# A change to a kernel

A Trainium2 kernel in raw Bass. Each change is traced through the code before it is run; then its result is given, and at the end why.

## The inputs

From the reference program:

~~~python
D_MODEL = 1024
BATCH = 1
SEQ = 256
DEPTH = 1
DEC_BATCH = 8
DEC_SEQ = 1
PAST_LEN = 1024
PAGE_SIZE = 128
HEAD_DIM = 64
NSA_HEADS = 8
NSA_GROUPS = 2
NSA_HPG = NSA_HEADS // NSA_GROUPS
CMP_BLK = 32
CMP_STRIDE = 16
SEL_BLK = 64
N_SEL = 16
WINDOW = 512
MOBA_HEADS = 8
MOBA_BLK = 256
MOBA_TOPK = 3
N_BUCKETS = 32
MAX_DISTANCE = 1024
PEER_HEADS = 8
PEER_N_KEYS = 128
PEER_HALF = 128
PEER_TOPK = 16
N_EXPERTS = PEER_N_KEYS * PEER_N_KEYS
NSA_QB = 64
MOBA_QB = 16
PEER_BLK = 256
DN_ALPHA = (2 * DEPTH) ** 0.25
DN_BETA = (8 * DEPTH) ** -0.25
LN_EPS = 1e-5
NEG = -1e30
SPLIT_SIZES = (NSA_HEADS * HEAD_DIM, 4 * NSA_GROUPS * HEAD_DIM, 2 * NSA_GROUPS * HEAD_DIM,
               3 * NSA_HEADS, MOBA_HEADS * HEAD_DIM, 2 * MOBA_HEADS * HEAD_DIM, 2 * D_MODEL)
N_IN = sum(SPLIT_SIZES)
kernel_name = 'hybrid_nsa_moba_peer_step'
_drawn_inputs = setup_inputs
def setup_inputs(seed: int = 0) -> dict:
    key = jax.random.key(seed)
    ks = jax.random.split(key, 24)
    f32 = jnp.float32
    n_pages = PAST_LEN // PAGE_SIZE
    n_pool = (DEC_BATCH * n_pages * 5) // 4
    win_len = min(WINDOW, PAST_LEN)
    def nrm(k, shape, scale):
        return jax.random.normal(k, shape, f32) * scale
    page_table = jax.random.permutation(ks[5], n_pool)[:DEC_BATCH * n_pages].reshape(DEC_BATCH, n_pages).astype(jnp.int32)
    return {
        'x_prompt': nrm(ks[0], (BATCH, SEQ, D_MODEL), 1.0),
        'x_sample': nrm(ks[1], (DEC_BATCH, DEC_SEQ, D_MODEL), 1.0),
        'cache_nsa': nrm(ks[2], (DEPTH, n_pool, PAGE_SIZE, 4, NSA_GROUPS, HEAD_DIM), 1.0),
        'cache_moba': nrm(ks[3], (DEPTH, n_pool, PAGE_SIZE, 2, MOBA_HEADS, HEAD_DIM), 1.0),
        'state_nsa_win': nrm(ks[4], (DEPTH, DEC_BATCH, win_len, 2, NSA_GROUPS, HEAD_DIM), 1.0),
        'page_table': page_table,
        'w_in': nrm(ks[6], (DEPTH, D_MODEL, N_IN), D_MODEL ** -0.5),
        'nsa_cmp_pe': nrm(ks[7], (DEPTH, 2, CMP_BLK, HEAD_DIM), 0.02),
        'nsa_cmp_w': nrm(ks[8], (DEPTH, 2, CMP_BLK, HEAD_DIM, HEAD_DIM), (CMP_BLK * HEAD_DIM) ** -0.5),
        'w_branch_a': nrm(ks[9], (DEPTH, NSA_HEADS * HEAD_DIM, D_MODEL), (NSA_HEADS * HEAD_DIM) ** -0.5),
        'w_branch_b': nrm(ks[10], (DEPTH, MOBA_HEADS * HEAD_DIM, D_MODEL), (MOBA_HEADS * HEAD_DIM) ** -0.5),
        'w_out': nrm(ks[11], (DEPTH, D_MODEL, D_MODEL), DN_BETA * D_MODEL ** -0.5),
        'ln1_g': 1.0 + nrm(ks[12], (DEPTH, D_MODEL), 0.02),
        'ln1_b': nrm(ks[13], (DEPTH, D_MODEL), 0.02),
        'peer_wq': nrm(ks[14], (DEPTH, D_MODEL, PEER_HEADS * 2 * PEER_HALF), D_MODEL ** -0.5),
        'peer_keys': nrm(ks[15], (DEPTH, PEER_HEADS, 2, PEER_N_KEYS, PEER_HALF), PEER_HALF ** -0.5),
        'peer_u': nrm(ks[16], (DEPTH, N_EXPERTS, D_MODEL), D_MODEL ** -0.5),
        'peer_v': nrm(ks[17], (DEPTH, N_EXPERTS, D_MODEL), DN_BETA),
        'ln2_g': 1.0 + nrm(ks[18], (DEPTH, D_MODEL), 0.02),
        'ln2_b': nrm(ks[19], (DEPTH, D_MODEL), 0.02),
        'rel_bias': nrm(ks[20], (N_BUCKETS, NSA_HEADS + MOBA_HEADS), 0.5),
    }
def setup_inputs(seed=0):
    import zlib
    import numpy as np
    out = dict(_drawn_inputs(seed))
    spreads = {}
    factors = {'nsa_cmp_pe': 3.829, 'ln2_g': 2.91, 'ln2_b': 2.842}
    for name, (base, spread) in spreads.items():
        noise = np.random.default_rng([zlib.crc32(name.encode()), seed]).standard_normal(out[name].shape)
        drawn = base * np.exp(spread * noise) if base else spread * noise
        out[name] = jnp.asarray(drawn.astype(out[name].dtype))
    for name, factor in factors.items():
        out[name] = (out[name] * factor).astype(out[name].dtype)
    return out
~~~

## The kernel

This version passes the check below. Parts that the changes do not touch are left out, as marked.

~~~python
import math
from contextlib import ExitStack
import concourse.bass as bass
from concourse import mybir
F32 = mybir.dt.float32
U32 = mybir.dt.uint32
I32 = mybir.dt.int32
ALU = mybir.AluOpType
ACT = mybir.ActivationFunctionType
AXX = mybir.AxisListType.X
P = 128
D = 1024
KD = D // P
TP = 256
NB = 8
T = TP + NB
HD = 64
# ... lines 18 to 27 left out
ROWS = NB * 8
TOPK = 16
NH = 8
# ... lines 31 to 35 left out
W_MRG = W_CONV + 2
W_BRANCH = W_MRG + 16
W_OUT = W_BRANCH + 8
W_Q = W_OUT + 8
NW = W_Q + 16
RING = 8
# ... lines 42 to 53 stand in the diff
C_HM = C_MASKC + 2
C_GSUM = C_HM + 8
C_SELB = C_GSUM + ROWS
C_IDX = C_SELB + 8
C_DIAG = C_IDX + 16
# ... lines 59 to 63 left out
C_KRED = C_B24 + 3
NCONST = C_KRED + 8
def ring_slots():
    slots, before, loads, last, count = [], [], [], {}, {}
    for n in range(NW):
        slot = n % RING if n < W_MRG else (n - W_MRG) % PGRING if n < W_BRANCH else (n - W_BRANCH + PGRING) % RING
        if n >= W_BRANCH and n - W_BRANCH < RING and slot >= PGRING:
            last[slot] = None
        slots.append(slot)
        before.append(last.get(slot))
        last[slot] = n
        count[slot] = count.get(slot, 0) + 1
        loads.append(count[slot])
# ... lines 77 to 83 stand in the diff
    def __call__(self, ins):
        self.off += 1
        ins.then_inc(self.sem, 1)
        self.eng.wait_ge(self.sem, self.base + self.off)
    def loose(self, ins):
        self.off += 1
        ins.then_inc(self.sem, 1)
    def settle(self):
        self.eng.wait_ge(self.sem, self.base + self.off)
    def enter(self, i, per, first=0):
        self.start, self.per = self.base + self.off, per
        self.base, self.off = i * per + (self.start - first * per), 0
    def leave(self, turns):
        assert self.off == self.per, (self.off, self.per)
        self.base, self.off = 0, self.start + turns * self.per
def hybrid_layer(nc, a):
    ctx = ExitStack()
    with ctx:
        def sb(name, shape, dt=F32):
            return ctx.enter_context(nc.sbuf_tensor(name, shape, dt))
        def sem(name):
            return ctx.enter_context(nc.semaphore(name))
        cst = sb("cst", [P, NCONST])
        x_n = sb("x_n", [P, 3, D])
# ... lines 108 to 111 left out
        big = sb("big", [P, 16384])
        pg_r = sb("pg_r", [P, NPG * PGW])
        ps = ctx.enter_context(nc.psum_tensor("ps", [P, 8, 512], F32))
# ... lines 115 to 177 left out
        scores = feat_r[:, 0:6144]
        keysT = feat_r[:, 6144:8192].rearrange("p (n k) -> p n k", n=16)
        h_rep = feat_r[:, 8192:9216]
        kv_flat = kv_n[:, :, :, :].rearrange("p t n c -> p (t n c)")
        diag = kv_flat[:, 0:2048].rearrange("p (g s k) -> p g s k", g=GROUPS, s=UNROLL)
        qT2 = kv_flat[:, 2048:2048 + 2 * T].rearrange("p (r t) -> p r t", r=2)
        rest = kv_flat[:, 2576:2832].rearrange("p (c k) -> p c k", c=2)
        cand = kv_flat[:, 2832:3088]
        oneh = kv_flat[:, 3088:3344]
        val = kv_flat[:, 3344:3376].rearrange("p (c k) -> p c k", c=2)
        idu = kv_flat[:, 3376:3408].bitcast(U32).rearrange("p (c k) -> p c k", c=2)
        idf = kv_flat[:, 3408:3440].rearrange("p (c k) -> p c k", c=2)
        fpos = kv_flat[:, 3440:3456].bitcast(U32)
        fi = kv_flat[:, 3456:3472].bitcast(U32)
        fif = kv_flat[:, 3472:3488]
        ea = kv_flat[:, 3488:3504]
        eb = kv_flat[:, 3504:3520]
        best = kv_flat[:, 3520:3552].rearrange("p (c k) -> p c k", c=2)
        bexp = kv_flat[:, 3552:3584].rearrange("p (c k) -> p c k", c=2)
        gsum = sb("gsum", [P, 2])
        nbest = sb("nbest", [P, 2])
        alpha_id = qa_r[:, 0:P]
# ... lines 200 to 218 stand in the diff
        w_used = sem("w_used")
        brev_mm, brev_sb, bscr_out, bias_in = (
            sem(n) for n in ("brev_mm", "brev_sb", "bscr_out", "bias_in"))
        proj_sb, gates_sb = sem("proj_sb"), sem("gates_sb")
        kvt_mm, kvt_v, kvt_a = sem("kvt_mm"), sem("kvt_v"), sem("kvt_a")
        ct_in, kcx_sb, comp_sb, vct_mm, vct_sb = (
            sem(n) for n in ("ct_in", "kcx_sb", "comp_sb", "vct_mm", "vct_sb"))
        qza_sb, qzb_sb, qk_mm, s_sb_, mx_sb, exp_sb, tp_mm, pt_v, pt_a, pv_mm, o_sb = (
            sem(n) for n in ("qza_sb", "qzb_sb", "qk_mm", "s_sb", "mx_sb", "exp_sb", "tp_mm", "pt_v", "pt_a", "pv_mm", "o_sb"))
        qz_zero = sem("qz_zero")
        oT_mm, oT_v = sem("oT_mm"), sem("oT_v")
        winpg_in = sem("winpg_in")
        kv_in = [sem("kv_in0"), sem("kv_in1")]
        kv_used = [sem("kv_used0"), sem("kv_used1")]
        vp_in, vp_used, vd_used = ([sem(f"{nm}{q}") for q in range(4)] for nm in ("vp_in", "vp_used", "vd_used"))
        biasd_mm, biasd_sb, qbd_sb, ez_sb, sd_mm = (
            sem(n) for n in ("biasd_mm", "biasd_sb", "qbd_sb", "ez_sb", "sd_mm"))
        dmax_sb, dexp_sb, imp_rd, imp_mm, pd_sb, pdt_mm, pdt_sb, pnew_mm, pnz_sb = (
            sem(n) for n in ("dmax_sb", "dexp_sb", "imp_rd", "imp_mm", "pd_sb", "pdt_mm", "pdt_sb", "pnew_mm", "pnz_sb"))
        od_mm, od_sb, oc_mm, oTd_sb = (sem(n) for n in ("od_mm", "od_sb", "oc_mm", "oTd_sb"))
        m_sb, mix_sb, ln_in, h_sb, hT_mm, hT_sb = (
            sem(n) for n in ("m_sb", "mix_sb", "ln_in", "h_sb", "hT_mm", "hT_sb"))
        keys_in, q_sb, sc_mm, sc_sb = (sem(n) for n in ("keys_in", "q_sb", "sc_mm", "sc_sb"))
# ... lines 242 to 250 stand in the diff
        mgate_sb, mixt_mm, mixt_sb, kev_sb = (sem(n) for n in ("mgate_sb", "mixt_mm", "mixt_sb", "kev_sb"))
        MRG_BANK = [(3, 4)[i % 2] if i < 8 else i % 2 for i in range(16)]
        EXP_AFTER = (1, 2, 2, 2)
        out_w, out_kv, out_y = sem("out_w"), sem("out_kv"), sem("out_y")
        dve_own, pool_own, act_own = sem("dve_own"), sem("pool_own"), sem("act_own")
# ... lines 256 to 260 left out
        def load_values(eng, places, go):
            for half in range(2):
                eng.wait_ge(kv_used[half], NB)
            with eng.Fori(0, NB) as b:
                for q in places:
                    page = [eng.value_load(ptab[0:1, bass.ds(b * NPG + (2 * q + g), 1)], min_val=0, max_val=79) for g in range(2)]
                    eng.wait_ge(vd_used[q], b + 1)
                    eng.sem_inc(go, 1)
                    eng.wait_ge(vp_used[q], b + 1)
                    eng.sem_inc(go, 1)
                    for g in range(2):
                        eng.dma_start(pages[:, 2 * q + g:2 * q + g + 1, :],
                                      a["pack_kv"][1, bass.ds(page[g], 1), :, :].rearrange("a p c -> p a c")).then_inc(vp_in[q], 16)
        @block.sync
        def _(sp):
# ... lines 276 to 280 left out
            sp.dma_start(cst[:, :], a["consts"]).then_inc(cst_in, 16)
# ... lines 282 to 298 left out
            def load_chunk(which, b, first_page, buf, uses):
                if uses is not None:
                    sp.wait_ge(kv_used[buf], uses)
                for g in range(4):
                    page = sp.value_load(ptab[0:1, bass.ds(b * NPG + (first_page + g), 1)], min_val=0, max_val=79)
                    sp.dma_start(pages[:, buf * 4 + g:buf * 4 + g + 1, :],
                                 a["pack_kv"][which, bass.ds(page, 1), :, :].rearrange("a p c -> p a c")).then_inc(kv_in[buf], 16)
# ... lines 306 to 325 left out
            sp.dma_start(x_n[:, 0:2, :], a["x_prompt"].rearrange("(t p) d -> p t d", p=P)).then_inc(x_in, 16)
            sp.dma_start(x_n[0:NB, 2, :], a["x_sample"]).then_inc(x_in, 16)
            for i, nm in enumerate(("ln1_g", "ln1_b", "ln2_g", "ln2_b")):
                sp.wait_ge(w_used, W_BRANCH)
                sp.dma_start(ln_rows[:, i, :], a[nm].broadcast_to([P, D])).then_inc(ln_in, 16)
# ... lines 331 to 334 left out
            sp.dma_start(keysT, a["keysT"]).then_inc(keys_in, 16)
            for n in range(W_Q, NW):
                weight(n)
            sp.wait_ge(h_sb, 3)
# ... lines 339 to 355 stand in the diff
            sp.dma_start(a["y_sample"], x_n[0:NB, 2, :]).then_inc(out_y, 16)
            sp.wait_ge(out_y, 48)
            sp.wait_ge(out_w, 16)
            sp.wait_ge(out_kv, 16 * 9)
        @block.gpsimd
        def _(pool):
# ... lines 362 to 364 left out
            with pool.Fori(0, NB * NPG) as g:
                page = pool.value_load(ptab[0:1, bass.ds(g, 1)], min_val=0, max_val=79)
                pool.dma_start(big[:, :].rearrange("p (g k) -> p g k", k=2 * PAGE)[:, bass.ds(g, 1), :],
                               a["pack_cmp"][bass.ds(page, 1), :, :].rearrange("a p k -> p a k")).then_inc(ct_in, 16)
            pool.wait_ge(brev_sb, 1)
            pool.dma_start(bias_scr, brev[:, :].unsqueeze(1).broadcast_to([16, P, 384])).then_inc(bscr_out, 16)
# ... lines 371 to 380 left out
            def stage_q(j, first):
                for m, tile in ((0, T_QA), (1, T_QB)):
# ... lines 383 to 385 left out
                    for r in range(2):
                        pool.tensor_copy(qz[r * HD:(r + 1) * HD, m:m + 1, r, :],
                                         feat[r * HD:(r + 1) * HD, bass.ds(j + tile, 1), 0:TP]).then_inc(done, 1)
# ... lines 389 to 396 left out
            for r in range(2):
                rows = slice(r * HD, (r + 1) * HD)
                for j in range(NPAIR):
                    st = j * 66 + r
                    own(pool.tensor_scalar(qm[rows, st:st + 264 * 7 + 1:264], feat[rows, T_QB + j, TP:T], SCALE, None, ALU.mult))
                    st = j + 4 * r
                    own(pool.tensor_scalar(qa_r[rows, st:st + 72 * 7 + 1:72], feat[rows, T_QA + j, TP:T], SCALE, None, ALU.mult))
            own.settle()
            pool.engine_nop().then_inc(qbd_sb, 1)
# ... lines 406 to 449 stand in the diff
            nc.scalar.copy(brev[:, :], ps[0:16, 0, 0:384]).then_inc(brev_sb, 1)
            act.sem_inc(proj_sb, 2)
            with act.Fori(0, T_MRG // 2) as i:
                for j in range(2):
                    act.wait_ge(w_used, i * 2 + (j + 1))
                    nc.scalar.copy(feat[:, bass.ds(i * 2 + j, 1), :], ps[:, j:j + 1, 0:T]).then_inc(proj_sb, 1)
# ... lines 456 to 465 left out
            for g in range(1, 12, 2):
                act.wait_ge(kvt_mm, g + 1)
                n = 4 if g % 4 < 3 else 2
                src = ps[:, 2 + g % 2, 0:n * P].rearrange("p (n c) -> p n c", c=P)
                dst = (kv_n[:, g // 4, (g % 4) * 4:(g % 4) * 4 + n, :] if g < 8
                       else smp_n[:, (g % 4) * 4:(g % 4) * 4 + n, :])
                nc.scalar.copy(dst, src if g < 8 else src[0:NB]).then_inc(kvt_a, 1)
# ... lines 473 to 482 left out
            for c in range(2):
                act.wait_ge(w_used, W_CONV + c + 1)
                for g in range(2):
                    src, dst = slice((1 - g) * HD, (2 - g) * HD), slice(g * HD, (g + 1) * HD)
                    lo = 1 - g
                    nc.scalar.copy(other_p[dst, c, :], ps[src, 1 + c, 18 * g + lo:18 * g + lo + 17]).then_inc(csh_sb, 1)
                    nc.scalar.copy(other[dst, c, :, :], ps[src, 4 + 2 * c + g, :].rearrange("p (b n) -> p b n", b=NB)[:, :, lo:lo + NCMP_D]
                                   ).then_inc(csh_sb, 1)
            def exps(u, s):
                act.wait_ge(mx_sb, u + 1)
                w = NCMP_P if s == 0 else None
                for t in range(2):
                    for r in range(2):
# ... lines 496 to 501 left out
                        nc.scalar.activation(v, v, ACT.Exp, bias=small[:, 8 * (s % 2) + i:8 * (s % 2) + i + 1],
                                             accum_out=small[:, 8 * (s % 2) + 4 + i:8 * (s % 2) + 5 + i]).then_inc(exp_sb, 1)
            def turn(u, s):
# ... lines 505 to 525 left out
            for i, v in enumerate((pc, pm, psl, pw)):
# ... lines 527 to 530 left out
                nc.scalar.activation(v, v, ACT.Exp, bias=small[0:ROWS, 32 + i:33 + i],
                                     accum_out=small[0:ROWS, 36 + i:37 + i]).then_inc(dexp_sb, 1)
# ... lines 533 to 553 left out
            for tt in (0, 2):
                act.wait_ge(hT_mm, tt + 1)
                r = P if tt < 2 else NB
                for k in range(KD):
                    nc.scalar.activation(xT[:, k, tt * P:tt * P + r], ps[:, (2, 4, 6)[tt] + k // 4, (k % 4) * P:(k % 4) * P + r], ACT.Identity,
                                         bias=lnT[:, 1, k:k + 1], scale=lnT[:, 0, k:k + 1]).then_inc(hT_sb, 1)
# ... lines 560 to 563 left out
                nc.scalar.copy(qT2[:, n % 2, :], ps[:, n % 2, 0:T]).then_inc(q_sb, 1)
            def keep_scores(n):
                act.wait_ge(sc_mm, n + 1)
                nc.scalar.copy(scores.rearrange("p (t n k) -> p t n k", t=3, n=16)[:, 0:2, n, :],
# ... lines 568 to 579 stand in the diff
                act.wait_ge(gel_sb, g + 1)
                for s in range(UNROLL):
                    own.loose(nc.scalar.activation(wts[:, q, s:s + 1], weight_of(s), ACT.Copy, scale=gel[:, q, s:s + 1]))
                own.settle()
                for s in range(UNROLL):
                    out, src = (diag[:, q, s, 0:NB], cst[:, C_KRED:C_KRED + NB]) if sample else (diag[:, q, s, :], ident)
# ... lines 586 to 598 stand in the diff
                    own.enter(h, GROUPS * UNROLL, lo)
                    for q in range(GROUPS):
                        head_group(tt, h, q)
                own.leave(hi - lo)
# ... lines 603 to 606 left out
            for n in range(2, AHEAD):
                query(n)
                if n > 2:
# ... lines 610 to 617 stand in the diff
            heads(0, 3, 7)
            for q in range(GROUPS):
                head_group(0, 7, q)
            for q in range(GROUPS):
                head_group(1, 0, q)
            deviation(0)
            heads(1, 1, 7)
# ... lines 625 to 632 stand in the diff
        def _(pe):
            mm, tp = nc.tensor.matmul, nc.tensor.transpose
            pe.wait_ge(tab_in, 32)
# ... lines 636 to 693 left out
            def scores(u, j, s):
# ... lines 695 to 744 left out
            def decode_scores(c):
                half, b = divmod(c, NB)
# ... lines 747 to 895 left out
            def key_scores(n):
                pe.wait_ge(q_sb, n + 1)
                if n >= 2:
                    pe.wait_ge(sc_sb, 2 * (n - 1))
# ... lines 900 to 911 left out
            def residual(tt):
                for c in range(2):
                    if tt < 2:
                        mm(ps[:, 4 + 2 * tt + c, :], alpha_id, x_n[:, tt, c * 512:(c + 1) * 512], start=True, stop=False)
                    else:
# ... lines 917 to 931 stand in the diff
            key_scores(0)
            key_scores(1)
            for n in range(2, AHEAD):
                query(n)
                if n > 2:
                    key_scores(n - 1)
# ... lines 938 to 945 stand in the diff
                    key_scores(AHEAD + g - 1)
            pe.wait_ge(q_sb, 16)
            residual(2)
            for tt, first in ((0, 3), (1, 0)):
                with pe.Fori(first, 7) as h:
                    for q in range(GROUPS):
# ... lines 952 to 958 stand in the diff
            own = Chain(dve, dve_own)
            v = nc.vector
            TT, TS, STT = v.tensor_tensor, v.tensor_scalar, v.scalar_tensor_tensor
            for q in range(4):
                dve.sem_inc(vd_used[q], 1)
                dve.sem_inc(vp_used[q], 1)
            own.loose(v.memset(ez[:, :, :], 0.0))
            dve.wait_ge(bscr_out, 16)
            for g in range(0, 12, 2):
                dve.wait_ge(kvt_mm, g + 1)
                n = 4
                src = ps[:, 2 + g % 2, 0:n * P].rearrange("p (n c) -> p n c", c=P)
                dst = (kv_n[:, g // 4, (g % 4) * 4:(g % 4) * 4 + n, :] if g < 8 else smp_n[:, (g % 4) * 4:(g % 4) * 4 + n, :])
                v.tensor_copy(dst, src if g < 8 else src[0:NB]).then_inc(kvt_v, 1)
# ... lines 973 to 992 left out
            for c in range(2):
                dve.wait_ge(csh_sb, 4 * (c + 1))
                half = [slice(g * HD, (g + 1) * HD) for g in range(2)]
# ... lines 996 to 998 left out
                for g in range(2):
                    dst = (kc_dk[:, :], vc_dT)[c].rearrange("p (b n) -> p b n", b=NB)
                    STT(dst[half[g]], ps[half[g], 4 + 2 * c + g, :].rearrange("p (b n) -> p b n", b=NB)[:, :, g:g + NCMP_D],
                        kc_p[half[g], c, 16:17], other[half[g], c, :, :], ALU.add, ALU.add).then_inc(comp_sb, 1)
# ... lines 1003 to 1011 left out
            def add_bias(u, j, s):
# ... lines 1013 to 1017 left out
                if s == 0:
# ... lines 1019 to 1023 left out
                    v.tensor_reduce(mx, buf[:, 0:60].rearrange("p (i n) -> p i n", i=4), AXX, ALU.max, negate=True).then_inc(mx_sb, 1)
                    v.engine_nop().then_inc(s_sb_, 1)
                else:
# ... lines 1027 to 1034 left out
                    v.tensor_reduce(mx[:, 0:2], buf[:, 512:768].rearrange("p (i n) -> p i n", i=2), AXX, ALU.max, negate=True).then_inc(mx_sb, 1)
                    v.engine_nop().then_inc(s_sb_, 1)
            def weigh(u, j, s):
# ... lines 1038 to 1057 left out
                src = ps[:, 4, 0:256].rearrange("p (t r d) -> p t r d", t=2, r=2)
# ... lines 1059 to 1157 left out
            TT(pnz[:, :, :], sm[0:NB, 96:120].unsqueeze(1).broadcast_to([NB, NB, 24]),
               cst[0:NB, C_DIAG:C_DIAG + 8].unsqueeze(2).broadcast_to([NB, NB, 24]), ALU.mult).then_inc(pnz_sb, 1)
            first_head = PE_COLS // HD
            def weigh_pages(b):
                for half in range(2):
                    for q in (2 * half, 2 * half + 1):
                        dve.wait_ge(vp_in[q], 32 * (b + 1))
                        TT(vprod[:, 2 * (q % 2):2 * (q % 2) + 2, :].rearrange("p g (h d) -> p g h d", d=HD),
                           pages[:, 2 * q:2 * q + 2, PE_COLS:512].rearrange("p g (h d) -> p g h d", d=HD),
                           pTm[:, 2 * q:2 * q + 2, b * 8 + first_head:b * 8 + 8].unsqueeze(3).broadcast_to([P, 2, 8 - first_head, HD]),
                           ALU.mult).then_inc(vd_used[q], 1)
# ... lines 1169 to 1177 left out
            def own_columns(b):
# ... lines 1179 to 1182 left out
                TT(sel_m[:, b % 2, :], ps[0:NB, 4 + 2 * (b % 2), :], cst[0:NB, C_MM:C_MM + 512], ALU.mult).then_inc(od_sb, 1)
# ... lines 1184 to 1190 left out
            for n in range(8):
# ... lines 1192 to 1196 left out
                TT(mT[:, n, :], mT[:, n, :], mtmp[:, 0:T], ALU.add).then_inc(m_sb, 1)
# ... lines 1198 to 1204 left out
            for n in range(8):
# ... lines 1206 to 1208 left out
                STT(x_n[0:NB, 2, cols], x_n[0:NB, 2, cols], ALPHA, ps[0:NB, 2 + n % 2, 2 * P:3 * P], ALU.mult, ALU.add).then_inc(mix_sb, 1)
# ... lines 1210 to 1217 left out
            TS(dev1[:, 1, :], mean_var[:, :, 1], EPS, None, ALU.add).then_inc(var_sb, 1)
            dve.wait_ge(std_sb, 1)
            own(v.reciprocal(dev1[:, 1, :], dev1[:, 0, :]))
            for tt in range(3):
                r = P if tt < 2 else NB
                TS(x_n[0:r, tt, :], x_n[0:r, tt, :], mean_var[0:r, tt, 0:1], dev1[0:r, 1, tt:tt + 1], ALU.subtract, ALU.mult).then_inc(nrm_sb, 1)
            dve.wait_ge(ln_in, 80)
            dve.wait_ge(hT_mm, 2)
            for k in range(KD):
                TS(xT[:, k, P:TP], ps[:, 4 + k // 4, (k % 4) * P:(k % 4 + 1) * P], lnT[:, 0, k:k + 1], lnT[:, 1, k:k + 1], ALU.mult, ALU.add).then_inc(hT_sb, 1)
# ... lines 1228 to 1243 left out
            def layer_norm(tt, g, done, src=None):
                r = P if tt < 2 else NB
                xr = x_n[0:r, tt, :]
                src = xr if src is None else src
                own.loose(v.bn_stats(stats[0:r, 0:6], src[:, 0:512]))
                own.loose(v.bn_stats(stats[0:r, 6:12], src[:, 512:1024]))
                own.settle()
                own(v.bn_aggr(stats[0:r, 12:14], stats[0:r, 0:12].rearrange("p (a b) -> p a b", a=2)))
                TS(stats[0:r, 14:15], stats[0:r, 13:14], EPS, None, ALU.add).then_inc(var_sb, 1)
                dve.wait_ge(std_sb, norms[0] + 1)
                norms[0] += 1
                own(v.reciprocal(stats[0:r, 14:15], stats[0:r, 15:16]))
# ... lines 1256 to 1267 stand in the diff
                    own.settle()
                    carry()
# ... lines 1270 to 1312 stand in the diff
                dve.sem_inc(nm_sb, 1)
            def dot(g, q, turn, hrow):
# ... lines 1315 to 1363 stand in the diff
    "y_prompt": (TP, D), "y_sample": (NB, D), "nsa_prompt": (TP, 512), "moba_prompt": (TP, 1024),
    "win_prompt": (TP, 256), "nsa_sample": (NB, 512), "moba_sample": (NB, 1024), "win_sample": (NB, 512, 256),
}
OUT_NAMES = list(OUT_SHAPES)
# ... lines 1368 to 1372 left out
def shape_constants(np):
    def one_hot(dist):
        flat = np.asarray(dist).reshape(-1)
        oh = np.zeros((33, flat.size), np.float32)
        rows = np.where(flat < 0, 32, bucket(np, np.maximum(flat, 0)))
        oh[rows, np.arange(flat.size)] = 1.0
# ... lines 1379 to 1402 left out
def kernel(**inputs):
# ... lines 1404 to 1437 left out
    tab_ext = np.concatenate([rb_p, np.full((1, 16), NEG, np.float32)], axis=0)
    tab_dec = np.stack([np.tile(rb[:, 0:8], (1, NB)), np.tile(rb[:, 8:16], (1, NB))], axis=1)
    onehot, consts = shape_constants(np)
    keysT = i["peer_keys"][0].reshape(16, P, P).transpose(2, 0, 1)
    arrays = {
        "tab_ext": tab_ext, "tab_dec": tab_dec, "onehot": onehot, "consts": consts,
        "xT": x_all.T.reshape(KD, P, T).transpose(1, 0, 2).reshape(P, KD * T),
        "x_prompt": i["x_prompt"][0], "x_sample": i["x_sample"][:, 0], "wall": wall,
        "win_state": win.reshape(NB, 512, 256), "page_table": i["page_table"].reshape(1, NB * NPG),
        "pack_cmp": pack_cmp, "pack_kv": np.stack([pack_k, pack_v]), "win_kT": win_kT, "win_vr": win_vr,
# ... lines 1448 to 1454 stand in the diff
    for name, v in arrays.items():
        v = np.ascontiguousarray(v)
        feeds[name] = v
        aps[name] = nc.dram_tensor(name, v.shape, mybir.dt.from_np(v.dtype), kind="ExternalInput").ap()
    for name, shape in OUT_SHAPES.items():
        aps[name] = nc.dram_tensor(name, shape, F32, kind="ExternalOutput").ap()
    hybrid_layer(nc, aps)
    r = run(nc, [feeds], core_ids=[0]).results[0]
    return (
        r["y_prompt"].reshape(1, TP, D), r["y_sample"].reshape(NB, 1, D),
# ... lines 1465 to 1468 left out
~~~

## The check

Each version is built for the chip and then run in the instruction-level simulator with its race detector on. The run must end, and the outputs must be finite and agree with the reference within bounds. A version can fail by a data race, a semaphore race, a deadlock, NaN or inf, wrong values, a read of memory that it has not written, or a refusal by the build. The simulator fills memory that was never written with NaN and refuses most reads of bytes that still belong to an earlier tile.

## Change 1, to the kernel above

~~~diff
--- before.py
+++ after.py
@@ -42,12 +42,14 @@
 PGRING = 3
 PGW = 640
 PE_COLS = 1 * P
-UNROLL = 4
-GROUPS = 4
+UNROLL = 2
+GROUPS = 8
 HEAD_T = 2
+SLOTS = 8
+TURN_G = SLOTS // UNROLL
 TURN0 = (0, P // 8, P // 4)
 TURNS = P // 4 + 1
-AHEAD = 16 + 2 - 3 * GROUPS
+AHEAD = 16 + 2 - 3 * 4
 C_ID = 0
 C_ONE = C_ID + P
 C_MASKC = C_ONE + P
@@ -77,7 +79,11 @@
     return slots, before, loads
 W_SLOT, W_BEFORE, W_LOADS = ring_slots()
 def found(tt, h):
-    return h + 1 if tt == 0 else h * 2 + (NH + 1)
+    if tt == 0:
+        return h + 1
+    return NH + 1 if isinstance(h, int) and h == 0 else h + (NH + 2)
+FOUND_S = NH + 2
+ROWS_S = NB * NH
 class Chain:
     def __init__(self, eng, sem):
         self.eng, self.sem, self.base, self.off = eng, sem, 0, 0
@@ -200,19 +206,18 @@
         ln_rows = pg_r[:, 0:4096].rearrange("p (n d) -> p n d", n=4)
         gk = sb("gk", [P, 3, P])
         eidx = sb("eidx", [P, 3, P], U32)
-        idx_u = sb("idx_u", [P, 2, UNROLL], U32)
-        idx_v = sb("idx_v", [P, 2, UNROLL], U32)
+        idx_r = sb("idx_r", [P, 2, SLOTS], U32)
         dots = sb("dots", [P, GROUPS, UNROLL])
         gel = sb("gel", [P, GROUPS, UNROLL])
         wts = sb("wts", [P, GROUPS, UNROLL])
         gk_s = sb("gk_s", [P, 8])
         eidx_s = sb("eidx_s", [P, 8], U32)
-        u_rows = big[:, 0:8192].rearrange("p (s d) -> p s d", s=8)
-        v_rows = big[:, 8192:16384].rearrange("p (s d) -> p s d", s=8)
+        uv_rows = big[:, :].rearrange("p (s c) -> p s c", s=SLOTS)
         bias_scr = nc.dram_tensor("bias_scr", (16, P, 384), F32).ap()
         h_scr = nc.dram_tensor("h_scr", (NB, D), F32).ap()
         g_scr = nc.dram_tensor("g_scr", (NB, P), F32).ap()
         e_scr = nc.dram_tensor("e_scr", (NB, P), U32).ap()
+        s_scr = nc.dram_tensor("s_scr", (NB, NH * 256), F32).ap()
         cst_in, tab_in, oh_in, pt_in, xT_in, x_in = (sem(n) for n in ("cst_in", "tab_in", "oh_in", "pt_in", "xT_in", "x_in"))
         pe_in = sem("pe_in")
         w_in = [sem(f"w_in{i}") for i in range(RING)]
@@ -242,9 +247,9 @@
         fsub_sb, gexp_sb, e_sb, hs_out, gs_out, es_out, hrep_in, gks_in, eis_in = (
             sem(n) for n in ("fsub_sb", "gexp_sb", "e_sb", "hs_out", "gs_out", "es_out", "hrep_in", "gks_in", "eis_in"))
         idx_st, idx_go = sem("idx_st"), sem("idx_go")
-        u_in = [sem(f"u_in{i}") for i in range(8)]
-        v_in = [sem(f"v_in{i}") for i in range(8)]
-        u_used, v_used, gel_sb = sem("u_used"), sem("v_used"), sem("gel_sb")
+        uv_in = [sem(f"uv_in{i}") for i in range(SLOTS)]
+        dot_sb, v_used, gel_sb = sem("dot_sb"), sem("v_used"), sem("gel_sb")
+        ss_out, ss_in = sem("ss_out"), sem("ss_in")
         diag_sb, nm_sb, y_sb, dve_go = sem("diag_sb"), sem("nm_sb"), sem("y_sb"), sem("dve_go")
         nrm_sb, csh_sb, sp_go, pool_go = sem("nrm_sb"), sem("csh_sb"), sem("sp_go"), sem("pool_go")
         var_sb, std_sb = sem("var_sb"), sem("std_sb")
@@ -339,17 +344,21 @@
             sp.dma_start(h_scr, x_n[0:NB, 2, :]).then_inc(hs_out, 16)
             sp.wait_ge(hs_out, 16)
             sp.dma_start(h_rep, h_scr.unsqueeze(1).broadcast_to([NB, TOPK, D])).then_inc(hrep_in, 16)
-            sp.wait_ge(y_sb, 1)
-            sp.dma_start(a["y_prompt"][0:P, :], x_n[:, 0, :]).then_inc(out_y, 16)
-            sp.wait_ge(nm_sb, 3 * NH)
-            sp.dma_start(g_scr, gk[0:NB, 2, :]).then_inc(gs_out, 16)
-            sp.dma_start(e_scr, eidx[0:NB, 2, :]).then_inc(es_out, 16)
+            sp.wait_ge(sc_sb, 32)
+            sp.dma_start(s_scr, scores[0:NB, 4096:6144]).then_inc(ss_out, 16)
+            sp.wait_ge(ss_out, 16)
+            sp.dma_start(scores[0:ROWS_S, 4096:4352], s_scr.rearrange("b (h k) -> (b h) k", h=NH)).then_inc(ss_in, 16)
+            sp.wait_ge(nm_sb, FOUND_S)
+            sp.dma_start(g_scr.rearrange("b (h k) -> (b h) k", h=NH), gk[0:ROWS_S, 2, 0:TOPK]).then_inc(gs_out, 16)
+            sp.dma_start(e_scr.rearrange("b (h k) -> (b h) k", h=NH), eidx[0:ROWS_S, 2, 0:TOPK]).then_inc(es_out, 16)
             sp.wait_ge(gs_out, 16)
             sp.wait_ge(es_out, 16)
             with nc.allow_non_contiguous_dma(reason="a small re-layout"):
                 for h in range(NH):
                     sp.dma_start(gk_s[:, h:h + 1], g_scr.rearrange("n (h k) -> n k h", h=NH)[:, :, h:h + 1]).then_inc(gks_in, 16)
                     sp.dma_start(eidx_s[:, h:h + 1], e_scr.rearrange("n (h k) -> n k h", h=NH)[:, :, h:h + 1]).then_inc(eis_in, 16)
+            sp.wait_ge(y_sb, 1)
+            sp.dma_start(a["y_prompt"][0:P, :], x_n[:, 0, :]).then_inc(out_y, 16)
             sp.wait_ge(y_sb, 2)
             sp.dma_start(a["y_prompt"][P:TP, :], x_n[:, 1, :]).then_inc(out_y, 16)
             sp.wait_ge(y_sb, 3)
@@ -406,44 +415,30 @@
             with pool.Fori(1, NPAIR) as j:
                 stage_q(j, False)
             load_values(pool, (1, 3), pool_go)
-            def fetch(kind, half, turn, idx_ap, count):
-                if not (isinstance(turn, int) and turn == 0):
-                    pool.wait_ge((u_used, v_used)[kind], turn * 8 + (4 * half - 4))
-                    pool.sem_inc(idx_go, 1)
-                staged = (idx_u, idx_v)[kind]
-                pool.tensor_copy(staged[:, half, :], idx_ap).then_inc(idx_st, 1)
-                pool.wait_ge(idx_st, count)
+            def fetch_turn(turn, half, idx_ap):
+                zero = isinstance(turn, int) and turn == 0
+                pool.tensor_copy(idx_r[:, half, :], idx_ap).then_inc(idx_st, 1)
+                pool.wait_ge(idx_st, turn + 1)
                 pool.sem_inc(idx_go, 1)
-                table, slots, landed = ((a["peer_u"], u_rows, u_in), (a["peer_v"], v_rows, v_in))[kind]
-                for s in range(UNROLL):
-                    slot = half * UNROLL + s
-                    off = bass.IndirectOffsetOnAxis(ap=staged[:, half, s:s + 1], axis=0)
-                    pool.indirect_dma_start(slots[:, slot, :], None, table, off).then_inc(landed[slot], 16)
-            def fetch_turn(turn, at, src, before):
-                zero = isinstance(turn, int) and turn == 0
-                c = 1 if zero else turn * 4
-                fetch(0, 0, turn, src(at), c)
-                if not zero:
-                    fetch(1, 1, turn + (-1), before, c + 1)
-                fetch(0, 1, turn, src(at + UNROLL), 2 if zero else c + 2)
-                fetch(1, 0, turn, src(at), 3 if zero else c + 3)
-            before = None
+                for g in range(TURN_G):
+                    if not zero:
+                        pool.wait_ge(v_used, turn * SLOTS + (UNROLL * (g + 1) - SLOTS))
+                        pool.sem_inc(idx_go, 1)
+                    for s in range(UNROLL):
+                        slot = g * UNROLL + s
+                        off = bass.IndirectOffsetOnAxis(ap=idx_r[:, half, slot:slot + 1], axis=0)
+                        pool.indirect_dma_start(uv_rows[:, slot, :], None, a["peer_uv"], off).then_inc(uv_in[slot], 16)
+            def rows_of_head(tt, h):
+                pool.wait_ge(e_sb, found(tt, h))
+                pool.sem_inc(idx_go, 1)
+                for i in range(HEAD_T):
+                    fetch_turn(h * HEAD_T + (TURN0[tt] + i), i, eidx[:, tt, bass.ds(h * TOPK + i * SLOTS, SLOTS)])
             for tt in range(2):
-                src = lambda at, tt=tt: eidx[:, tt, bass.ds(at, UNROLL)]
-                def rows_of_head(h, peeled):
-                    pool.wait_ge(e_sb, found(tt, h))
-                    pool.sem_inc(idx_go, 1)
-                    for i in range(HEAD_T):
-                        at = h * TOPK + i * 8
-                        fetch_turn(h * HEAD_T + (TURN0[tt] + i), at, src, before if peeled and i == 0 else src(at + (-UNROLL)))
-                rows_of_head(0, True)
+                rows_of_head(tt, 0)
                 with pool.Fori(1, NH) as h:
-                    rows_of_head(h, False)
-                before = src(P - UNROLL)
+                    rows_of_head(tt, h)
             pool.wait_ge(eis_in, 16 * NH)
-            fetch_turn(TURN0[2], 0, lambda at: eidx_s[:, bass.ds(at, UNROLL)], before)
-            before = eidx_s[:, UNROLL:2 * UNROLL]
-            fetch(1, 1, TURNS - 1, before, 4 * TURNS)
+            fetch_turn(TURN0[2], 0, eidx_s[:, :])
         @block.scalar
         def _(act):
             act.wait_ge(brev_mm, 1)
@@ -568,12 +563,12 @@
                                ps[:, 2 + n % 2, 0:2 * P].rearrange("p (t k) -> p t k", t=2)).then_inc(sc_sb, 1)
                 nc.scalar.copy(scores[0:NB, (32 + n) * P:(33 + n) * P], ps[0:NB, 2 + n % 2, 2 * P:3 * P]).then_inc(sc_sb, 1)
             def expert_exps(count, c):
-                r = (P, NB)[c]
+                r = (P, ROWS_S)[c]
                 act.wait_ge(fsub_sb, count)
                 nc.scalar.activation(bexp[0:r, c, :], best[0:r, c, :], ACT.Exp, bias=nbest[0:r, c:c + 1],
                                      accum_out=gsum[0:r, c:c + 1]).then_inc(gexp_sb, 1)
             def weights(g, q, weight_of, sample=False):
-                act.wait_ge(u_used, g * UNROLL + UNROLL)
+                act.wait_ge(dot_sb, g * UNROLL + UNROLL)
                 nc.scalar.activation(gel[:, q, :], dots[:, q, :], ACT.Gelu).then_inc(gel_sb, 1)
                 if not (isinstance(g, int) and g < GROUPS):
                     act.wait_ge(v_used, g * UNROLL + (UNROLL - GROUPS * UNROLL))
@@ -586,13 +581,13 @@
                     nc.scalar.activation(out, src, ACT.Copy, scale=wts[:, q, s:s + 1]).then_inc(diag_sb, 1)
             def head_group(tt, h, q):
                 last = isinstance(h, int) and h == NH - 1
-                if q == (1 if tt == 0 and isinstance(h, int) and h == 0 else 0) and not (last and tt == 1):
-                    expert_exps(NH + 1 if last else found(tt, h + 1), 0)
-                if q == 2 and (last and tt == 0 or tt == 1 and not last):
-                    expert_exps(NH + 2 if last else h * 2 + (NH + 4), 1)
+                if q == 4 and not (last and tt == 1):
+                    expert_exps(NH + 1 if last else h + (NH + 3) if tt else found(0, h + 1), 0)
+                if q == 6 and last and tt == 0:
+                    expert_exps(FOUND_S, 1)
                 if q == 0:
                     act.wait_ge(nm_sb, found(tt, h))
-                weights(h * GROUPS + (2 * TURN0[tt] + q), q,
+                weights(h * GROUPS + (TURN_G * TURN0[tt] + q), q,
                         lambda s: gk[:, tt, bass.ds(h * TOPK + (q * UNROLL + s), 1)])
             def heads(tt, lo, hi):
                 with act.Fori(lo, hi) as h:
@@ -610,8 +605,10 @@
                     keep_scores(n - 1)
             expert_exps(1, 0)
             head_group(0, 0, 0)
+            head_group(0, 0, 1)
             for g in range(17 - AHEAD):
-                head_group(0, *divmod(g + 1, GROUPS))
+                for i in range(2):
+                    head_group(0, *divmod(2 * g + 2 + i, GROUPS))
                 if AHEAD + g < 16:
                     query(AHEAD + g)
                 keep_scores(AHEAD + g - 1)
@@ -625,8 +622,8 @@
             for q in range(GROUPS):
                 head_group(1, 7, q)
             act.wait_ge(gks_in, 16 * NH)
-            for q in range(2):
-                weights(2 * TURN0[2] + q, q, lambda s: gk_s[:, q * UNROLL + s:q * UNROLL + s + 1], sample=True)
+            for q in range(TURN_G):
+                weights(TURN_G * TURN0[2] + q, q, lambda s: gk_s[:, q * UNROLL + s:q * UNROLL + s + 1], sample=True)
             deviation(1)
             deviation(2)
         @block.tensor
@@ -917,15 +914,15 @@
                         mm(ps[0:NB, c, :], alpha_id[0:NB, 0:NB], x_n[0:NB, 2, c * 512:(c + 1) * 512], start=True, stop=False)
             def add_rows(tt, h, q):
                 for s in range(UNROLL):
-                    slot = (q % 2) * UNROLL + s
-                    pe.wait_ge(diag_sb, h * TOPK + (8 * TURN0[tt] + q * UNROLL + s + 1))
-                    pe.wait_ge(v_in[slot], h * (16 * HEAD_T) + (16 * (TURN0[tt] + q // 2) + 16))
-                    stop = isinstance(h, int) and s == UNROLL - 1 and (tt == 2 and q == 1 or h == 7 and q == GROUPS - 1)
+                    slot = (q % TURN_G) * UNROLL + s
+                    pe.wait_ge(diag_sb, h * TOPK + (SLOTS * TURN0[tt] + q * UNROLL + s + 1))
+                    stop = isinstance(h, int) and s == UNROLL - 1 and (tt == 2 and q == TURN_G - 1 or h == 7 and q == GROUPS - 1)
                     for c in range(2):
+                        row = uv_rows[:, slot, D + c * 512:D + (c + 1) * 512]
                         if tt < 2:
-                            last = mm(ps[:, 4 + 2 * tt + c, :], diag[:, q, s, :], v_rows[:, slot, c * 512:(c + 1) * 512], start=False, stop=stop)
+                            last = mm(ps[:, 4 + 2 * tt + c, :], diag[:, q, s, :], row, start=False, stop=stop)
                         else:
-                            last = mm(ps[0:NB, c, :], diag[:, q, s, 0:NB], v_rows[:, slot, c * 512:(c + 1) * 512], start=False, stop=stop)
+                            last = mm(ps[0:NB, c, :], diag[:, q, s, 0:NB], row, start=False, stop=stop)
                     last.then_inc(v_used, 1)
             query(0)
             query(1)
@@ -938,8 +935,9 @@
             pe.wait_ge(h_sb, 4)
             residual(0)
             residual(1)
-            for g in range(3 * GROUPS):
-                add_rows(0, *divmod(g, GROUPS))
+            for g in range(12):
+                for i in range(2):
+                    add_rows(0, *divmod(2 * g + i, GROUPS))
                 if AHEAD + g < 16:
                     query(AHEAD + g)
                 if AHEAD + g <= 16:
@@ -952,7 +950,7 @@
                         add_rows(tt, h, q)
                 for q in range(GROUPS):
                     add_rows(tt, 7, q)
-            for q in range(2):
+            for q in range(TURN_G):
                 add_rows(2, 0, q)
         @block.vector
         def _(dve):
@@ -1256,12 +1254,12 @@
                 own(TS(xr, src, stats[0:r, 12:13], stats[0:r, 14:15], ALU.subtract, ALU.mult))
                 own(TT(xr, xr, ln_rows[0:r, g, :], ALU.mult))
                 TT(xr, xr, ln_rows[0:r, g + 1, :], ALU.add).then_inc(done, 1)
-            def find(tt, h, c):
-                r = P if tt < 2 else NB
+            def find(tt, h, part):
+                r, c = (P, 0) if tt < 2 else (ROWS_S, 1)
                 halves = range(2)
+                gv = best[0:r, c, :]
                 carry = lambda: dve.sem_inc(dve_go, 1)
-                own(v.tensor_copy(rest[0:r, :, :].rearrange("p c k -> p (c k)"), scores[0:r, bass.ds(h * 256 + tt * 2048, 256)]))
-                for k in (0, 8):
+                def largest(k):
                     carry()
                     for i in halves:
                         own.loose(v.max(val[0:r, i, k:k + 8], rest[0:r, i, :]))
@@ -1270,43 +1268,48 @@
                     for i in halves:
                         own.loose(v.max_index(idu[0:r, i, k:k + 8], val[0:r, i, k:k + 8], rest[0:r, i, :]))
                     own.settle()
-                    if k == 0:
-                        carry()
-                        for i in halves:
-                            own.loose(v.match_replace(rest[0:r, i, :], val[0:r, i, 0:8], rest[0:r, i, :], -3.0e38))
-                        own.settle()
-                own.loose(v.tensor_copy(idf[0:r], idu[0:r]))
-                own(TT(cand[0:r].rearrange("p (i j) -> p i j", i=16), val[0:r, 0, :].unsqueeze(2).broadcast_to([r, 16, 16]),
-                       val[0:r, 1:2, :].broadcast_to([r, 16, 16]), ALU.add))
-                gv = best[0:r, c, :]
-                carry()
-                own(v.max(gv[:, 0:8], cand[0:r]))
-                own.loose(TS(nbest[0:r, c:c + 1], gv[:, 0:1], -1.0, None, ALU.mult))
-                carry()
-                own(v.max_index(fpos[0:r, 0:8], gv[:, 0:8], cand[0:r]))
-                carry()
-                own(v.match_replace(cand[0:r], gv[:, 0:8], cand[0:r], -3.0e38))
-                carry()
-                own(v.max(gv[:, 8:16], cand[0:r]))
-                dve.sem_inc(fsub_sb, 1)
-                carry()
-                own(v.max_index(fpos[0:r, 8:16], gv[:, 8:16], cand[0:r]))
-                io = cst[0:r, C_IDX:C_IDX + 16].unsqueeze(1).broadcast_to([r, 16, 16])
-                oh = oneh[0:r].rearrange("p (k i) -> p k i", k=16)
-                for half, dst in ((0, ea), (1, eb)):
-                    if half == 0:
-                        own(TS(fi[0:r], fpos[0:r], 4, None, ALU.logical_shift_right))
-                    else:
-                        own(TS(fi[0:r], fpos[0:r], 15, None, ALU.bitwise_and))
-                    own(v.tensor_copy(fif[0:r], fi[0:r]))
-                    own(TT(oh, fif[0:r].unsqueeze(2).broadcast_to([r, 16, 16]), io, ALU.is_equal))
-                    own(TT(oh, oh, idf[0:r, half:half + 1, :].broadcast_to([r, 16, 16]), ALU.mult))
-                    own(v.tensor_reduce(dst[0:r], oh, AXX, ALU.add))
-                own(STT(ea[0:r], ea[0:r], 128.0, eb[0:r], ALU.mult, ALU.add))
-                own(v.tensor_copy(eidx[0:r, tt, bass.ds(h * TOPK, TOPK)], ea[0:r]))
-                dve.sem_inc(e_sb, 1)
-            def normalise(tt, h, c, count):
-                r = P if tt < 2 else NB
+                if part == 0:
+                    own(v.tensor_copy(rest[0:r, :, :].rearrange("p c k -> p (c k)"), scores[0:r, bass.ds(h * 256 + tt * 2048, 256)]))
+                    largest(0)
+                    carry()
+                    for i in halves:
+                        own.loose(v.match_replace(rest[0:r, i, :], val[0:r, i, 0:8], rest[0:r, i, :], -3.0e38))
+                    own.settle()
+                elif part == 1:
+                    largest(8)
+                    own.loose(v.tensor_copy(idf[0:r], idu[0:r]))
+                    own(TT(cand[0:r].rearrange("p (i j) -> p i j", i=16), val[0:r, 0, :].unsqueeze(2).broadcast_to([r, 16, 16]),
+                           val[0:r, 1:2, :].broadcast_to([r, 16, 16]), ALU.add))
+                elif part == 2:
+                    carry()
+                    own(v.max(gv[:, 0:8], cand[0:r]))
+                    own.loose(TS(nbest[0:r, c:c + 1], gv[:, 0:1], -1.0, None, ALU.mult))
+                    carry()
+                    own(v.max_index(fpos[0:r, 0:8], gv[:, 0:8], cand[0:r]))
+                    carry()
+                    own(v.match_replace(cand[0:r], gv[:, 0:8], cand[0:r], -3.0e38))
+                    carry()
+                    own(v.max(gv[:, 8:16], cand[0:r]))
+                    dve.sem_inc(fsub_sb, 1)
+                    carry()
+                    own(v.max_index(fpos[0:r, 8:16], gv[:, 8:16], cand[0:r]))
+                else:
+                    io = cst[0:r, C_IDX:C_IDX + 16].unsqueeze(1).broadcast_to([r, 16, 16])
+                    oh = oneh[0:r].rearrange("p (k i) -> p k i", k=16)
+                    for half, dst in ((0, ea), (1, eb)):
+                        if half == 0:
+                            own(TS(fi[0:r], fpos[0:r], 4, None, ALU.logical_shift_right))
+                        else:
+                            own(TS(fi[0:r], fpos[0:r], 15, None, ALU.bitwise_and))
+                        own(v.tensor_copy(fif[0:r], fi[0:r]))
+                        own(TT(oh, fif[0:r].unsqueeze(2).broadcast_to([r, 16, 16]), io, ALU.is_equal))
+                        own(TT(oh, oh, idf[0:r, half:half + 1, :].broadcast_to([r, 16, 16]), ALU.mult))
+                        own(v.tensor_reduce(dst[0:r], oh, AXX, ALU.add))
+                    own(STT(ea[0:r], ea[0:r], 128.0, eb[0:r], ALU.mult, ALU.add))
+                    own(v.tensor_copy(eidx[0:r, tt, bass.ds(h * TOPK, TOPK)], ea[0:r]))
+                    dve.sem_inc(e_sb, 1)
+            def normalise(tt, h, count):
+                r, c = (P, 0) if tt < 2 else (ROWS_S, 1)
                 dve.wait_ge(gexp_sb, count)
                 own(v.reciprocal(gsum[0:r, c:c + 1], gsum[0:r, c:c + 1]))
                 own(TS(gk[0:r, tt, bass.ds(h * TOPK, TOPK)], bexp[0:r, c, :], gsum[0:r, c:c + 1], None, ALU.mult))
@@ -1315,49 +1318,56 @@
                 if not (isinstance(g, int) and g < GROUPS):
                     dve.wait_ge(gel_sb, g + (1 - GROUPS))
                 for s in range(UNROLL):
-                    slot = (q % 2) * UNROLL + s
-                    dve.wait_ge(u_in[slot], turn * 16 + 16)
-                    v.tensor_tensor_reduce(out=u_rows[:, slot, :], in0=u_rows[:, slot, :], in1=hrow, scale=1.0, scalar=0.0,
-                                           op0=ALU.mult, op1=ALU.add, accum_out=dots[:, q, s:s + 1]).then_inc(u_used, 1)
-            def head(tt, h, coming, late=0):
+                    slot = (q % TURN_G) * UNROLL + s
+                    dve.wait_ge(uv_in[slot], turn * 16 + 16)
+                    v.tensor_tensor_reduce(out=uv_rows[:, slot, 0:D], in0=uv_rows[:, slot, 0:D], in1=hrow, scale=1.0, scalar=0.0,
+                                           op0=ALU.mult, op1=ALU.add, accum_out=dots[:, q, s:s + 1]).then_inc(dot_sb, 1)
+            def head(tt, h, before, after):
                 for q in range(GROUPS):
-                    if q % 2 == late and q // 2 < len(coming):
-                        find(*coming[q // 2][0:3])
-                    dot(h * GROUPS + (2 * TURN0[tt] + q), q, h * HEAD_T + (TURN0[tt] + q // 2), x_n[:, tt, :])
-                for job in coming:
-                    normalise(*job)
-            def coming(tt, h):
-                one = [(tt, h + 1, 0, found(tt, h + 1))]
-                return one + [(2, h + 1, 1, h * 2 + (NH + 4))] if tt else one
+                    for job in before.get(q, ()):
+                        find(*job)
+                    dot(h * GROUPS + (TURN_G * TURN0[tt] + q), q, h * HEAD_T + (TURN0[tt] + q // TURN_G), x_n[:, tt, :])
+                    for job in after.get(q, ()):
+                        normalise(*job)
+            def steady(tt, h):
+                if tt == 0:
+                    dve.wait_ge(sc_sb, h * 4 + 12)
+                head(tt, h, {0: [(tt, h + 1, 2)], 1: [(tt, h + 1, 3)], 6: [(tt, h + 2, 0)], 7: [(tt, h + 2, 1)]},
+                     {6: [(tt, h + 1, h + (NH + 3) if tt else h + 2)]})
             def heads(tt, lo, hi, per):
                 with dve.Fori(lo, hi) as h:
                     own.enter(h, per, lo)
-                    if tt == 0:
-                        dve.wait_ge(sc_sb, h * 4 + 8)
-                    head(tt, h, coming(tt, h))
+                    steady(tt, h)
                 own.leave(hi - lo)
             dve.wait_ge(sc_sb, 4)
-            find(0, 0, 0)
-            normalise(0, 0, 0, 1)
+            for part in range(4):
+                find(0, 0, part)
+            normalise(0, 0, 1)
             dve.wait_ge(sc_sb, 8)
+            find(0, 1, 0)
+            find(0, 1, 1)
             at = own.base + own.off
-            head(0, 0, coming(0, 0), late=1)
+            steady(0, 0)
             per = own.base + own.off - at
-            heads(0, 1, 7, per)
-            head(0, 7, [(1, 0, 0, NH + 1), (2, 0, 1, NH + 2)])
+            heads(0, 1, 6, per)
+            head(0, 6, {0: [(0, 7, 2)], 1: [(0, 7, 3)], 6: [(1, 0, 0)], 7: [(1, 0, 1)]}, {6: [(0, 7, NH)]})
+            dve.wait_ge(ss_in, 16)
+            head(0, 7, {0: [(1, 0, 2)], 1: [(1, 0, 3)], 2: [(2, 0, 0)], 3: [(2, 0, 1)], 4: [(2, 0, 2)], 5: [(2, 0, 3)],
+                        6: [(1, 1, 0)], 7: [(1, 1, 1)]}, {6: [(1, 0, NH + 1)], 7: [(2, 0, FOUND_S)]})
             at = own.base + own.off
-            head(1, 0, coming(1, 0))
+            steady(1, 0)
             per = own.base + own.off - at
             def tile_out(tt):
                 dve.wait_ge(v_used, 8 * (TURN0[tt] + P // 8 if tt < 2 else TURNS))
                 src = ps[0:NB, 0:2, :] if tt == 2 else ps[:, 4 + 2 * tt:6 + 2 * tt, :]
                 layer_norm(tt, 2, y_sb, src.rearrange("p a b -> p (a b)"))
             tile_out(0)
-            heads(1, 1, 7, per)
-            head(1, 7, [])
+            heads(1, 1, 6, per)
+            head(1, 6, {0: [(1, 7, 2)], 1: [(1, 7, 3)]}, {6: [(1, 7, 2 * NH + 1)]})
+            head(1, 7, {}, {})
             dve.wait_ge(hrep_in, 16)
-            for q in range(2):
-                dot(2 * TURN0[2] + q, q, TURN0[2], h_rep)
+            for q in range(TURN_G):
+                dot(TURN_G * TURN0[2] + q, q, TURN0[2], h_rep)
             tile_out(1)
             tile_out(2)
 OUT_SHAPES = {
@@ -1448,7 +1458,7 @@
         "peT": np.concatenate([pe, pe], axis=2), "keysT": keysT,
         "ln1_g": i["ln1_g"], "ln1_b": i["ln1_b"], "ln2_g": i["ln2_g"], "ln2_b": i["ln2_b"],
         "ln1_T": np.stack([i["ln1_g"].reshape(KD, P).T, i["ln1_b"].reshape(KD, P).T], axis=1),
-        "peer_u": i["peer_u"][0], "peer_v": i["peer_v"][0],
+        "peer_uv": np.concatenate([i["peer_u"][0], i["peer_v"][0]], axis=1),
     }
     nc = bacc.Bacc("TRN2", target_bir_lowering=False, num_devices=1)
     feeds, aps = {}, {}
~~~

### Trace

1. The hunks in order.
- Constants: `UNROLL` 4→2, `GROUPS` 4→8, new `SLOTS` 8 and `TURN_G` 4; `AHEAD` is written with 4, so it stays 6.
- `found`, `FOUND_S` = 10 and `ROWS_S` = 64: the order of the searches.
- Buffers: `idx_u`/`idx_v` become `idx_r`; `u_rows`/`v_rows` become `uv_rows` over all of `big`; `s_scr` is new in DRAM.
- Semaphores: `uv_in[8]`, `dot_sb`, `ss_out`, `ss_in` are new.
- sync: sample scores go out to `s_scr` and return as 64 rows; `g_scr` and `e_scr` are written from 64 rows; the first `y_prompt` store moves down.
- gpsimd: one gather per slot from `peer_uv`.
- scalar: new places for `expert_exps`, two groups per old step in the opening.
- tensor: `add_rows` over 8 groups, two per old step, banks 4 to 7 and 0 to 1.
- vector: `find` split into four parts, new `steady` and `head` schedules, waits on `sc_sb`.
- Host: `peer_uv` concatenated to [16384, 2048].

2. Space and shapes. `idx_r` holds 2*8 words per partition, as much as `idx_u` and `idx_v` together. `diag` needs 8*2*128 = 2048 columns and its view is `kv_flat[:, 0:2048]`. `uv_rows` is 8 slots of 2048 columns = 16384, the width of `big`. The host rows are 1024+1024 wide, so a gather fills a slot exactly. Nothing grows.

3. Gathers. Does a gather overwrite rows still in use? At turn 1, g = 0 waits `v_used` for 1*8 + (2-8) = 2, and slots 0 and 1 are then consumed by the PE. The `dot` write to `uv_rows[:, slot, 0:D]` precedes the weights through `dot_sb`, and these precede `diag_sb` and the PE. At turn 2, `idx_r` half 0 is rewritten; turn 1's last wait was for 8, so all gathers of turn 0 have landed. The last turn is 32, half 0, after turn 31 on half 1. The waits `v_used` close this.

4. Ordering of search counts. `e_sb` comes from part 3: (0,0) to (0,7) give 8; `head(0, 7, ...)` gives (1,0) at q = 1, count 9, and (2,0) at q = 5, count 10; (1,1) at q = 1 of the next head gives 11. `found(1, 0)` = 9, `found(1, 1)` = 11, `FOUND_S` = 10. `nm_sb` has the same order: (1,0) after q = 6, (2,0) after q = 7. Scalar exps: tile 0 head 7 uses 9 at q = 4 and 10 at q = 6; tile 1 head h uses h+11; head 6 gives 17 = 2*NH+1. They agree.

5. Scratch of the searches. Parts 2 and 3 of head h+1 at q = 0 and 1 read `cand` and `idf`; part 1 of head h+2 rewrites them at q = 7. The vector instructions of parts 2 and 3 carry `own` waits. `best` is rewritten in the next head's part 2, after `normalise` has waited `gexp_sb` for the activation that reads it. Closed.

6. Sample scores. sync waits `sc_sb` 32, which is 16 `keep_scores` of two increments. It stores `scores[0:NB, 4096:6144]`, waits `ss_out`, then writes `scores[0:64, 4096:4352]`; the vector engine waits `ss_in` 16 before `head(0, 7, ...)`. Row b*8+h holds the 256 scores of that head, the order in which `g_scr` is stored again. Closed, provided `sc_sb` reaches 32.

7. The opening of the score pipeline. On scalar the loop `for n in range(2, AHEAD)` runs n = 2..5 and calls `keep_scores(n - 1)` for n = 3, 4, 5: scores 2, 3, 4. Scores 0 and 1 are kept in or near lines left out; the printed vector wait for 4 and the PE wait `2 * (n - 1)` fit that. With 0 to 4 kept, `sc_sb` = 10. Then come `expert_exps(1, 0)`, `head_group(0, 0, 0)`, `head_group(0, 0, 1)`, and for g = 0 groups 2 and 3, `query(6)`, and only then `keep_scores(AHEAD + g - 1)` = `keep_scores(5)`, which lifts `sc_sb` to 12.

8. Vector side. It waits 4, runs `find(0, 0, part)` and `normalise(0, 0, 1)`, waits 8, runs `find(0, 1, 0)` and `find(0, 1, 1)`. Next `steady(0, 0)` starts with `dve.wait_ge(sc_sb, h * 4 + 12)`, at h = 0 a wait for 12. It stands before `head`, so before every `dot`. At that point `dot_sb` = 0.

9. Can score 5 arrive without a dot? Scalar: `head_group(0, 0, 0)` calls `weights`, whose first line is `act.wait_ge(dot_sb, g * UNROLL + UNROLL)`, for 2. Only `dot` increments `dot_sb`. So scalar stops before `keep_scores(5)` with `sc_sb` at 10.

10. Does the PE have a way round? Its loop before `residual` issues `key_scores` 2, 3, 4. `key_scores(AHEAD + g - 1)` = `key_scores(5)` comes after `add_rows(0, 0, 0)` and `add_rows(0, 0, 1)`. The first of these waits `diag_sb` for 1, and `diag_sb` is incremented by scalar in `weights`, after `dot_sb`. So the PE stops as well; its wait alone would close a second cycle.

11. Test against the total: could `sc_sb` carry a hidden offset of 2? g = 0..10 keeps scores 5..15, with 0..4 before: 16 scores, 32 increments, the number sync needs before it reads all sample scores. The PE wait `2 * (n - 1)` before reuse of bank `2 + n % 2` equals exactly the increments of scores 0..n-2. An offset would spoil both guards, so 10 stands.

12. Is the demand for 12 only wrong in its place? Part 0 of head 2 reads key scores 4 and 5, so 12 is the right number for that read. But the read is at q = 6, while the wait is at the top of the head. In the replaced code head 0 ran after a wait for 8 only, and 12 was first asked in head 1, after head 0's dots had released scalar. Head 1 in the new version asks 16, meaning score 7: scalar keeps it at g = 2 after groups up to 7, all of head 0, so that wait would be met. Only the first trip is circular.

13. gpsimd does not help: turn 0 needs `e_sb` 1 and fetches the 8 slots, then turn 1 waits `v_used` 2, which the PE never gives. All compute queues then stand: vector on `sc_sb` 12, scalar on `dot_sb` 2, PE on `diag_sb` 1. The Trainium skill's hang page names an unsatisfiable set of semaphore waits as a usual cause of a kernel-level hang.

14. Weighing. Steps 2 to 6 leave no race, space or value fault on the printed lines. Steps 7 to 12 give a cycle independent of timing: `sc_sb` 12 needs score 5, score 5 stands behind groups 0 and 1 on PE and 0 to 3 on scalar, and those need dots behind the wait for 12. The forecast is a deadlock early in the expert phase, before any later access can matter.

Verdict before the run: it deadlocks (chance of passing: 3 in 100).

### Result

The version deadlocked.

~~~text
DeadlockException: Deadlock detected!
simulate(): machine quiescent with 49 timeline(s) still parked — deadlock:
  core 0 I-1154: parked on SemWait { wait: SyncWait { sync_type: semaphore, id: 209, ant_name: Some("v_used"), wait_mode: sem_ge_imm, wait_value: Some(2), wait_reg: None }, receive_overhead_ns: 8 }
  core 0 I-1804: parked on SemWait { wait: SyncWait { sync_type: semaphore, id: 208, ant_name: Some("dot_sb"), wait_mode: sem_ge_imm, wait_value: Some(2), wait_reg: None }, receive_overhead_ns: 8 }
[cut]
~~~

## Trying a fix

Steps 8 to 13 found it: the message, cut after two waits, shows scalar on `dot_sb` 2 and gpsimd on `v_used` 2; vector's `sc_sb` 12 is not printed. The wait must stand directly before part 0's read, behind the dots that release score 5, with its count unchanged.

~~~diff
--- before.py
+++ after.py
@@ -1270,4 +1270,6 @@
                     own.settle()
                 if part == 0:
+                    if tt == 0:
+                        dve.wait_ge(sc_sb, h * 4 + 4)
                     own(v.tensor_copy(rest[0:r, :, :].rearrange("p c k -> p (c k)"), scores[0:r, bass.ds(h * 256 + tt * 2048, 256)]))
                     largest(0)
@@ -1331,6 +1333,4 @@
                         normalise(*job)
             def steady(tt, h):
-                if tt == 0:
-                    dve.wait_ge(sc_sb, h * 4 + 12)
                 head(tt, h, {0: [(tt, h + 1, 2)], 1: [(tt, h + 1, 3)], 6: [(tt, h + 2, 0)], 7: [(tt, h + 2, 1)]},
                      {6: [(tt, h + 1, h + (NH + 3) if tt else h + 2)]})
~~~

Head h+2 at q = 6 still asks for h * 4 + 12, now after the dots of groups 0 to 5; scalar needs only groups 0 to 3 and the PE 0 and 1 for score 5. For `find(0, 0, 0)` and `find(0, 1, 0)` the waits repeat 4 and 8. No `own` count changes. The main risk is a race in the new full-width `uv_rows` or the sample path that the deadlock hid; the printed orders look closed. Chance of passing: 80 in 100.

The patched version passed the check.

The pass confirms that the circular wait is gone and that no race or value fault showed behind it in the simulator; the patched version was not run on a chip. The patch cures the fault. It keeps the split search, its place at q = 6 and the guard on the scores, and gives up nothing of the change. It adds two waits that repeat 4 and 8 before `find(0, 0, 0)` and `find(0, 1, 0)`. The printed lines show no other place to mend.

## Why change 1 failed

The rule comes from the code: an engine must not wait for increments that depend on work which the same engine issues only after that wait. Before the change, head 0 ran its dots behind a wait for 8 only, and 12 was first asked in head 1, when those dots had already released scalar. The cycle holds on every schedule, so a chip would hang as well (not run).

The trace in hindsight. The forecast was right, and by the real cause. Steps 7 to 10 decided it. Step 12 also found that the count fits the read and only the place of the wait is wrong, which the patched version confirms: it asks the same count right before the read. Steps 9 and 13 predicted the two waits that the message prints.

Step 7 rested on left-out scalar lines for scores 0 and 1; step 11 backed the count with the total of 32. The pass of the patched version supports the clearances of steps 2 to 6 in the simulator only.

To carry over. When work is moved earlier, as this search is by a head, so that a wait comes sooner or its count rises, check on every trip, and first on the first one, that the increments it needs do not stand behind work that the waiting engine issues only after that wait. Place the wait at the read that needs it.
